# A change to a kernel

A Trainium2 kernel in raw Bass. Each change is traced through the code before it is run; then its result is given, and at the end why.

## The inputs

From the reference program:

~~~python
D_MODEL = 1024
BATCH = 1
SEQ = 512
DEPTH = 2
DEC_BATCH = 1
DEC_SEQ = 32
PAST_LEN = 1024
CHUNK = 64
Q_BLOCK = 128
MLA_HEADS = 8
MLA_D_NOPE = 64
MLA_D_ROPE = 32
MLA_D_V = 64
MLA_Q_RANK = 256
MLA_KV_RANK = 256
MLA_SCALE = (MLA_D_NOPE + MLA_D_ROPE) ** -0.5
ROPE_THETA = 10000.0
MASK_VALUE = -1e30
HG_HEADS = 4
HG_DK = 128
HG_DV = 128
LB_TINY = 1e-30
CM_CHUNK = 128
CM_GROUPS = 4
CM_WIDTH = 512
CM_GROUP_DIM = CM_WIDTH // CM_GROUPS
D_FF = -(-8 * D_MODEL // (3 * 256)) * 256
ALPHA = (2 * DEPTH) ** 0.25
BETA = (8 * DEPTH) ** -0.25
EPS = 1e-5
SPLIT_SIZES = (MLA_Q_RANK, MLA_KV_RANK, MLA_D_ROPE,
               HG_HEADS * HG_DK, HG_HEADS * HG_DK, HG_HEADS * HG_DV, HG_HEADS * HG_DV,
               CM_WIDTH, CM_WIDTH, D_MODEL, D_MODEL, D_MODEL)
D_IN = sum(SPLIT_SIZES)
kernel_name = "hybrid_mla_hgrn2_chunkmlp_stream_step"
~~~

The reference program's inputs, by name, type and shape:

~~~text
x_prompt: float32 [1, 512, 1024]
x_sample: float32 [1, 32, 1024]
cache_mla_ckv: float32 [2, 1, 1024, 256]
cache_mla_krope: float32 [2, 1, 1024, 32]
state_hgrn: float32 [2, 1, 4, 128, 128]
emb_ln_g: float32 [1024]
emb_ln_b: float32 [1024]
w_in: float32 [2, 1024, 6688]
q_norm_g: float32 [2, 256]
w_uq: float32 [2, 256, 768]
w_uk: float32 [2, 256, 8, 64]
kv_norm_g: float32 [2, 256]
w_uv: float32 [2, 256, 8, 64]
hg_lb: float32 [2, 512]
hg_norm_g: float32 [2, 4, 128]
cm_ln_g: float32 [2, 512]
cm_ln_b: float32 [2, 512]
cm_ws: float32 [2, 4, 128, 128]
cm_bs: float32 [2, 4, 128]
w_pa: float32 [2, 512, 1024]
w_pb: float32 [2, 512, 1024]
w_pc: float32 [2, 512, 1024]
w_o: float32 [2, 1024, 1024]
ln1_g: float32 [2, 1024]
ln1_b: float32 [2, 1024]
w_up: float32 [2, 1024, 5632]
w_down: float32 [2, 2816, 1024]
ln2_g: float32 [2, 1024]
ln2_b: float32 [2, 1024]
~~~

## The kernel

This version passes the check below. Parts that the changes do not touch are left out, as marked.

~~~python
from contextlib import ExitStack
import itertools
import numpy as np
import concourse.bass as bass
from concourse import mybir
F32 = mybir.dt.float32
F32R = mybir.dt.float32r
BF16 = mybir.dt.bfloat16
U8 = mybir.dt.uint8
ALU = mybir.AluOpType
ACT = mybir.ActivationFunctionType
AX = mybir.AxisListType
P = 128
DEPTH, D = 2, 1024
NP, NS = 512, 32
T = NP + NS
HALF = T // 2
PAST = 1024
KD = D // P
QR, KVR, ROPE, NOPE, HEADS, DV = 256, 256, 32, 64, 8, 64
QD = NOPE + ROPE
# ... lines 22 to 28 left out
POOL_LO = (1, 3, 5)
LEVELS = [1, 2, 4, 8, 16, 32, 64]
C_CKV, C_KR, C_HQ = QR, QR + KVR, QR + KVR + ROPE
C_HF, C_HI, C_HG, C_CU, C_CV, C_GATE = (C_HQ + 512 * i for i in range(1, 7))
# ... lines 33 to 38 stand in the diff
    units = [(0, None, 0)]
    for r in range(4):
        units += [(None, 2 * r, 0), (None, 2 * r, 1), (None, 2 * r + 1, 0)]
        units += [(r + 1, None, 0)] if r < 3 else []
        units += [(None, 2 * r + 1, 1)]
    return units
MB_UNITS = merge_b_units()
def unit_mb(u):
# ... lines 47 to 54 stand in the diff
        pair, c, part = unit_mb(n)
        if pair is not None:
            slots += [("query", n, 0, 4), ("query", n, 1, 4), ("keys", n, 0, 2)]
        else:
# ... lines 59 to 62 left out
    def at_slot(r, i):
        return next(j for j, slot in enumerate(slots) if slot[:3] == ("part", U_MB + 1 + 5 * r, 0)) + i
# ... lines 65 to 70 left out
    for r in range(4):
        rows_at = {}
        for i in range(8):
# ... lines 74 to 77 left out
            other("ACT", ends[first] + DUE["exp"], "exp", e)
            other("DVE", ends[first] + DUE["norm"], "norm", e)
            rows_at[i] = later(first, ROWS_LATER)
            tensor(rows_at[i], "rows", e)
            other("DVE", ends[rows_at[i]] + DUE["rows_out"], "rows_out", e)
        for c in range(4):
            slot = later(rows_at[2 * c + 1], VALUES_LATER)
            tensor(slot, "values", 4 * r + c)
            other("ACT", ends[slot] + DUE["heads_out"], "heads_out", 4 * r + c)
        slot = at_slot(r, 2)
        tensor(slot, "latent_q", r)
        other("ACT", ends[slot] + DUE["ql_out"], "ql_out", r)
        slot = at_slot(r, -5) if r else 2
        tensor(slot, "w_uk", r)
        other("ACT", ends[slot] + DUE["ukT_out"], "ukT_out", r)
# ... lines 93 to 99 stand in the diff
        if kind == "query":
            other("ACT", end + DUE["q_out"], "q_out", pair, k)
            other("DVE", end + DUE["rope"], "rope", pair, k)
            other("DVE", end + DUE["turn"], "turn", pair, k)
        elif kind == "keys":
            other("ACT", end + DUE["k_out"], "k_out", n, pair)
            if pair == 0:
                other("ACT", end + DUE["yb"], "yb_hi")
                other("DVE", end + DUE["yb"], "yb_lo")
        elif k == (3 if part else 7):
            if part:
                other("DVE", end + DUE["merge"], "merge", n, c)
            else:
                other("ACT", end + DUE["tanh"], "tanh", n, c)
# ... lines 114 to 158 left out
    for j, (kind, n, k) in enumerate(slots):
# ... lines 160 to 198 left out
def program(nc, A, OUT, ctx):
    def sb(name, shape, dt=F32):
        return ctx.enter_context(nc.sbuf_tensor(name, shape, dt))
# ... lines 202 to 226 left out
    def at_off(name, off, shape, dt=F32):
# ... lines 228 to 240 left out
    ckvh, ckvl = at_off("ckvh", 26112, [P, 2, T], F32R), at_off("ckvl", 30464, [P, 2, T], F32R)
# ... lines 242 to 256 left out
    krT = at_off("krT", 114176, [P, T])
# ... lines 258 to 260 left out
    qp, kp = at_off("qp", 51712, [P, 2, T]), at_off("kp", 60416, [P, 2, T])
# ... lines 262 to 266 left out
    qlat, qrs = at_off("qlat", 116352, [P, 2, HEADS * NS]), at_off("qrs", 118400, [P, HEADS * NS])
# ... lines 268 to 276 left out
    ring = ctx.enter_context(nc.psum_tensor("ring", [P, 2048], F32))
    bank = [ring[:, 512 * i:512 * i + 512] for i in range(4)]
    PER = {
        "w_hi": UNITS, "w_lo": UNITS, "w_used": UNITS,
# ... lines 281 to 284 left out
    for n in range(UNITS + 2):
        two = U_MB <= n < U_MA and unit_mb(n)[0] is not None
        count[n % RAW] += 32 if two else 16
        LOAD_AT.append(count[n % RAW])
# ... lines 289 to 296 stand in the diff
        "res_a": 8, "res_b": 8, "res_s": 16,
        "xu_col_hi": 1, "xu_col_lo": 1, "xu_hi": KD, "xu_lo": KD, "ln_r": 1, "ln_m": 1,
        "x_prod": KD, "x_norm": KD, "x_res": KD,
        "vec_load": 16 * 7, "cm_load": 16 * 4, "lb_done": 2,
# ... lines 301 to 304 left out
        "s_load": 16, "s_out": 32, "h_sq": 5, "h_rstd": 5, "h_stat": 3, "h_og": 5, "h_y": 2, "yb_hi": 4, "yb_lo": 4,
        "lat_sq": 2, "lat_stat": 4, "lat_rstd": 2, "lat_done": 2, "kr_done": 1,
        "lat_hi": 2, "lat_lo": 2, "ktm_out": 16 * 4,
        "q_tile": 8, "q_nope": 8, "q_rope": 8, "q_turned": 8, "uv_copy": 2, "uk_copy": 4, "ql_rope": 8,
        "a_max": 32, "a_bias": 32, "a_inv": 32, "a_prob": 32,
        "c_load": 32, "c_new": 3, "s_fill": 3, "s_fill2": 1, "s_max": 2, "s_bias": 2, "s_exp": 2, "s_inv": 2, "s_prob": 2,
# ... lines 311 to 326 left out
    def inc(name, times=1):
        if first_layer[0]:
            used[name] = used.get(name, 0) + times
        return S_(name), (16 if name in DMA_SEMS else 1)
    def at(name, layer, k):
        assert k + BEFORE.get(name, 0) > 0 or isinstance(layer, int) and layer > 0, name
        return S_(name), layer * PER[name] + (k + BEFORE.get(name, 0))
    def x_split(layer, k):
        which, k = k // KD, k % KD
        mine = [j for j in range(KD) if (j in POOL_LO) == (k in POOL_LO)]
        return at("x_lo_pool" if k in POOL_LO else "x_lo_dve", layer, len(mine) * which + mine.index(k) + 1)
# ... lines 338 to 344 stand in the diff
    BEFORE.update({"x_hi": KD, "x_lo_pool": len(POOL_LO), "x_lo_dve": KD - len(POOL_LO)})
    PRIMED = {"vector": ("tile_free0", "tile_free1", "w_lo", "cv_var", "cv_norm", "h_lo"), "tensor": ("w_used",)}
    for names in PRIMED.values():
# ... lines 348 to 351 left out
    def tile_view(t):
        return acc[t % 2][:, :].rearrange("p (b c) -> p b c", b=2)[:, :, 0:HALF]
    def flat_view(t):
        return acc[t % 2][:, 0:T].rearrange("p (b c) -> p b c", b=2)
    def wide_group(name):
        b = group_at[name] % 4
        return ring[:, 512 * b:512 * b + T].rearrange("p (b c) -> p b c", b=2)
    def mean_view(which):
        if which:
            return tile_view(tile_at["mean1"])
        b = group_at["mean00"] % 4
        return ring[:, 512 * b:512 * b + 1024].rearrange("p (b c) -> p b c", b=2)[:, :, 0:HALF]
    def up_view(t):
        return acc[t % 2][:, 2:1022].rearrange("p (b c) -> p b c", b=2)[:, :, 0:HALF]
# ... lines 366 to 369 left out
    def two(ap):
        return ap.rearrange("p (b c) -> p b c", b=2)
    def tile_freed(name, layer, i=0, per=0):
        t = tile_at[name]
        return at(f"tile_free{t % 2}", layer, t // 2 + 1 + (per // 2) * i)
    def tile_free(name, times=1):
        return inc(f"tile_free{tile_at[name] % 2}", times)
    def group_ready(name, layer):
        return at("group_ready", layer, group_at[name] + 1)
    def group_freed(name, layer):
        g = group_at[name]
        return at(f"group_free{g % 4}", layer, g // 4 + 1)
    def group_free(name):
        return inc(f"group_free{group_at[name] % 4}")
# ... lines 384 to 411 left out
    def passed(eng, name):
        eng.sem_inc(S_(f"{name}_passed"), 1)
# ... lines 414 to 429 left out
        def load(l, n, dst, src, i=0, per=0, first=True):
# ... lines 431 to 500 left out
    def _(pe):
        ngroup = [0]
        ntile = [0]
        def group(name, layer, pro=False):
            g = ngroup[0]
            ngroup[0] += 1
            group_at[name] = g
            if not (pro and g < 4):
                if pro:
                    pe.wait_ge(S_(f"group_free{g % 4}"), g // 4)
                else:
                    pe.wait_ge(*at(f"group_free{g % 4}", layer, g // 4))
            return bank[g % 4]
        def tile(name, layer, i=0, per=0):
            t = ntile[0]
            ntile[0] += 1
            tile_at[name] = t
            pe.wait_ge(*at(f"tile_free{t % 2}", layer, t // 2 + (per // 2) * i))
            return acc[t % 2]
        def unit_ready(layer, n, i=0, per=0):
# ... lines 521 to 528 left out
        def wide(dst, n, ks, hi, lo, k0=0, start=True, stop=True, kw=P, off=0, col=0, ready=None):
            w1, w2 = whi[n % 2], wlo[n % 2]
            last = None
            for a in range(ks):
                if ready:
                    pe.wait_ge(*ready(a))
                c = off + a * kw + col
                for q, (w, x) in enumerate(((w1, hi), (w1, lo), (w2, hi))):
                    for b in range(2):
                        last = pe.matmul(dst[:, b * 512:b * 512 + HALF], w[:, c:c + P],
                                         x[:, k0 + a, b * HALF:(b + 1) * HALF],
                                         start=start and a == 0 and q == 0, stop=stop and a == ks - 1 and q == 2)
            return last
        def token_major(layer, first, name):
            dsts = None
            for n in range(4):
# ... lines 545 to 559 left out
                last.then_inc(*inc("w_used"))
        def proj(layer, n, name):
            unit_ready(layer, n)
            dst = tile(name, layer)
            wide(dst, n, KD, xh, xl).then_inc(*inc("w_used"))
# ... lines 565 to 589 left out
        def mix(layer, c):
            g = group(f"mix{c}", layer)
            pe.wait_ge(*at("cv_done", layer, c + 1))
            if c == 0:
                for k in range(4):
                    pe.wait_ge(*group_freed(f"ws{k}", layer))
# ... lines 596 to 603 left out
        def tree_level(layer, v):
            if v == 0:
                pe.wait_ge(*tile_freed("hq3", layer))
# ... lines 607 to 639 left out
        def chunk_out(layer, c):
            g = group(f"o{c}", layer)
            w, q0 = (P, c * P) if c < 4 else (NS, NP)
            if c == 0:
                for k in range(4):
                    pe.wait_ge(*group_freed(f"tree7_{k}", layer))
            if c == 4:
                pe.wait_ge(*at("s_load", layer, 16))
            elif c > 0:
                pe.wait_ge(*group_freed(f"st{c - 1}", layer))
# ... lines 650 to 657 left out
        def chunk_state(layer, c):
            g = group(f"st{c}", layer)
            pe.wait_ge(*group_freed(f"kt{c}", layer))
# ... lines 661 to 698 left out
        def latents_to_rows(layer):
# ... lines 700 to 706 left out
            pe.wait_ge(*at("kr_done", layer, 1))
            g = group("krtm", layer)
            passed(pe, "pe")
            for c in range(5):
                t0 = c * P if c < 4 else T - P
                last = pe.transpose(g[:, c * P:(c + 1) * P - (P - ROPE)] if c < 4 else g[:, ROPE:2 * ROPE],
                                    krT[64:96, t0:t0 + P], ident[64:96, 64:96])
            last.then_inc(*inc("group_ready"))
        def head_queries(layer, n, r, j):
            if j == 0:
                unit_ready(layer, n)
                if r == 0:
                    pe.wait_ge(*at("lat_lo", layer, 2))
# ... lines 720 to 727 stand in the diff
            for k in range(2):
                last = pe.transpose(g[:, k * P:(k + 1) * P], ukf[:, k, :], ident)
            last.then_inc(*inc("group_ready"))
        def latent_q(layer, r):
            g = group(f"ql{r}", layer)
            pe.wait_ge(*group_freed(f"ukT{r}", layer))
            pe.wait_ge(*at("q_nope", layer, 2 * r + 2))
            for k in range(2):
                for j in range(2):
                    c = (2 * k + j) * NS
                    last = pe.matmul(g[:, c:c + NS], ukT[0:NOPE, j, k * P:(k + 1) * P], qp[0:NOPE, j, NP:T], start=True, stop=True)
            last.then_inc(*inc("group_ready"))
        def scores(layer, e):
            h, c = head_chunk(e)
# ... lines 742 to 751 stand in the diff
            g = group(f"t{e}", layer)
            pe.wait_ge(*at("a_prob", layer, e + 1))
            nk = (head_chunk(e)[1] + 1) * P
# ... lines 755 to 757 left out
        def attend(layer, p):
            r, c = divmod(p, 4)
            g = group(f"a{p}", layer)
            for j in range(2):
                pe.wait_ge(*group_freed(f"t{2 * p + j}", layer))
# ... lines 763 to 782 left out
        def sample_scores(layer, e):
            if e == 0:
                pe.wait_ge(*group_freed("ql3", layer))
                pe.wait_ge(*at("ql_rope", layer, 8))
                pe.wait_ge(*group_freed("crT1", layer))
                pe.wait_ge(*at("c_new", layer, 3))
            for c in range(3):
# ... lines 790 to 794 left out
                pe.matmul(g[:, 0:n], qrs[:, e * P:(e + 1) * P], krTs[:, ks], start=False, stop=True).then_inc(*inc("group_ready"))
# ... lines 796 to 803 left out
        def sample_values(layer, e):
            g = group(f"sol{e}", layer)
            for c in range(3):
                pe.wait_ge(*group_freed(f"st{e}_{c}T", layer))
# ... lines 808 to 812 left out
        def sample_heads(layer, e):
            g = group(f"sa{e}", layer)
            pe.wait_ge(*group_freed(f"sol{e}", layer))
# ... lines 816 to 821 left out
        def early_mean(layer, which, name):
            pe.wait_ge(*tile_freed(name, layer))
            for b in range(2):
                g = group(f"early{which}{b}", layer)
                pe.matmul(g[:, 0:HALF], ones_v, y[:, 0, b * HALF:(b + 1) * HALF], start=True, stop=True).then_inc(*inc("group_ready"))
# ... lines 827 to 844 left out
        def first_norm_mean(layer, b):
            g = group(f"mean0{b}", layer)
            pe.matmul(g[:, 0:HALF], ones_d, ysum[:, b * HALF:(b + 1) * HALF], start=True, stop=True).then_inc(*inc("group_ready"))
# ... lines 848 to 936 left out
        for name in PRIMED["tensor"]:
            pe.sem_inc(S_(name), 1)
        for l in layers():
# ... lines 940 to 957 left out
            for c in range(8):
# ... lines 959 to 965 left out
                wide(dst, n, 4, ych, ycl).then_inc(*inc("w_used"))
# ... lines 967 to 973 left out
            def with_steps(n, count, k0, dst, start, stop, steps):
                for k in range(count):
                    last = wide(dst, n, 1, xh, xl, k0=k0 + k, off=k * P, start=start and k == 0, stop=stop and k == count - 1)
                    if k == count - 1:
                        last.then_inc(*inc("w_used"))
# ... lines 979 to 1003 left out
            for n in range(2):
# ... lines 1005 to 1014 left out
                last.then_inc(*inc("w_used"))
            pe.wait_ge(*used_unit(l, U_UV + 1))
            pe.sem_inc(*inc("group_ready"))
# ... lines 1018 to 1021 left out
            for step, *arg in merge_b_order("PE"):
# ... lines 1023 to 1027 left out
                elif step == "part":
# ... lines 1029 to 1037 left out
                    if k == count - 1:
                        last.then_inc(*inc("w_used"))
# ... lines 1040 to 1049 left out
            for step, *arg in merge_a_order("PE"):
                if step == "part":
# ... lines 1052 to 1060 left out
                    if k == count - 1:
                        last.then_inc(*inc("w_used"))
# ... lines 1063 to 1117 left out
            with pe.Fori(1, KF // 2) as i:
                for j in range(4):
# ... lines 1120 to 1123 left out
                    last.then_inc(*inc("w_used", KF // 2 - 1))
            ntile[0] = t0 + 2 * KF
            for c in range(8):
                for j, (k0, kn) in enumerate(DOWN):
# ... lines 1128 to 1131 left out
                    if c == 0:
                        pe.wait_ge(*at("h_lo", l, k0 + kn))
                    wide(dst, n, kn, hh, hl, k0=k0, start=j == 0, stop=j == 2).then_inc(*inc("w_used"))
# ... lines 1135 to 1145 left out
    def _(act):
        def copy(dst, src):
            return act.activation(dst, src, ACT.Copy)
        def loaded(l, n, i=0, per=0):
            act.wait_ge(S_(f"load{n % RAW}"), l * PER[f"load{n % RAW}"] + (LOAD_AT[n] + 4 * per * i))
        def slot_free(l, n, i=0, per=0):
            act.wait_ge(*at("w_used", l, max(n - 1, 0) + per * i))
# ... lines 1153 to 1177 left out
        def next_hi(l, n):
            if n in (U_KR, U_KR + 1):
                hi_rope_key(l, n)
            elif U_MC <= n < U_CKV:
                hi_part(l, n, width=SLOT if (n - U_MC) % 2 == 0 else 4 * P)
            elif n in (U_UV, U_UV + 1):
                loaded(l, n)
                copy(uvr[:, n - U_UV, :], raw[n % RAW][:, 0:512]).then_inc(*inc("uv_copy"))
                hi_part(l, n, width=512)
            elif U_MB <= n < U_MA:
                pair, c, part = unit_mb(n)
                if pair is not None:
                    hi_pair(l, n, pair)
                else:
                    hi_part(l, n, width=SLOT if part == 0 else 4 * P)
            elif U_MA <= n < U_WO:
                hi_part(l, n, width=4 * P if unit_ma(n)[1] else SLOT)
            elif U_DN <= n < UNITS:
                hi_part(l, n, width=DOWN[(n - U_DN) % 3][1] * P)
            else:
                hi_part(l, n)
        def gate(l, name, n, k):
            act.wait_ge(*used_unit(l, n))
            if k >= 2:
                act.wait_ge(*tile_freed(f"p{name}{k - 2}", l))
            act.activation(two(gs[:, k % 2, :]), tile_view(tile_at[f"g{name}{k}"]), ACT.Sigmoid).then_inc(*tile_free(f"g{name}{k}"))
        def early_mean(l, which):
            for b in range(2):
                act.wait_ge(*group_ready(f"early{which}{b}", l))
                copy((gs[:, 0, :] if which else tmp[:, :])[:, b * HALF:(b + 1) * HALF], gbank(f"early{which}{b}")[:, 0:HALF]).then_inc(*group_free(f"early{which}{b}"))
# ... lines 1208 to 1221 left out
        def last_square(l, name):
            act.activation(small[:, 80:81], eps, ACT.Sqrt)
            act.wait_ge(*tile_freed(name, l))
# ... lines 1225 to 1228 left out
        def first_norm(l):
# ... lines 1230 to 1234 left out
            copy(two(rs[:, :]), wide_group("rstd0")).then_inc(*inc("ln_r"))
            act.wait_ge(*at("ln_r", l, 1))
            act.sem_inc(*group_free("rstd0"))
            act.sem_inc(*group_free("rest0"))
# ... lines 1239 to 1242 left out
        def rows_out(i):
# ... lines 1244 to 1257 left out
        def second_norm(l):
# ... lines 1259 to 1262 left out
            copy(two(tmp[:, :]), mean_view(1)).then_inc(*tile_free("mean1"))
# ... lines 1264 to 1301 left out
        for l in layers():
            for n in range(1, 4):
                next_hi(l, n + 1)
            for c in range(5):
# ... lines 1306 to 1308 left out
                else:
                    act.wait_ge(*used_unit(l, 3))
                    act.activation(vcm[:, c, :], acc[tile_at["cv4"] % 2][:, 0:512], ACT.Gelu).then_inc(*tile_free("cv4"))
            for k in range(4):
                next_hi(l, U_CU + k + 1)
                act.wait_ge(*used_unit(l, U_CU + k))
                act.activation(two(u[:, k, :]), tile_view(tile_at[f"cu{k}"]), ACT.Gelu).then_inc(*tile_free(f"cu{k}"))
# ... lines 1316 to 1320 left out
            for c in range(5):
# ... lines 1322 to 1324 left out
                else:
                    act.wait_ge(*used_unit(l, U_HI + 3))
                    copy(vhi[:, c, :], acc[tile_at["hi4"] % 2][:, 0:512]).then_inc(*tile_free("hi4"))
            for k in range(4):
# ... lines 1329 to 1331 left out
                act.activation(two(F[:, k, :]), tv, ACT.Sigmoid).then_inc(*inc("f_sig"))
                act.activation(two(K[:, k, :]), tv, ACT.Sigmoid, scale=-1.0).then_inc(*tile_free(f"hf{k}"))
            for k in range(4):
                next_hi(l, U_HQ + k + 1)
                act.wait_ge(*used_unit(l, U_HQ + k))
                copy(two(Q[:, k, :]), tile_view(tile_at[f"hq{k}"])).then_inc(*tile_free(f"hq{k}"))
            for k in range(4):
                next_hi(l, U_HG + k + 1)
                act.wait_ge(*used_unit(l, U_HG + k))
                act.activation(two(og[:, k, :]), tile_view(tile_at[f"hg{k}"]), ACT.Sigmoid).then_inc(*inc("og_sig"))
# ... lines 1342 to 1359 left out
            def latent_out(n, t, name, k):
                act.wait_ge(*used_unit(l, n))
                copy(two(t[:, k, :]), tile_view(tile_at[f"{name}{k}"])).then_inc(*tile_free(f"{name}{k}"))
            def latent_squares(which, t, name):
                for k in range(2):
                    act.wait_ge(*tile_freed(f"{name}{k}", l))
# ... lines 1366 to 1368 left out
            def latent_std(which):
                act.wait_ge(*at("lat_stat", l, 2 * which + 1))
                act.activation(small[:, L_STD + 5 * which:L_STD + 5 * which + 5], acc[tile_at[f"latn{which}"] % 2][:, 0:5],
                               ACT.Sqrt, bias=eps).then_inc(*tile_free(f"latn{which}"))
            def hgrn_squares(c):
                w, q0 = (P, c * P) if c < 4 else (NS, NP)
                act.wait_ge(*group_freed(f"o{c}", l))
# ... lines 1376 to 1408 left out
            copy(ckvh[:, :, :], ckvn[:, :, :]).then_inc(*inc("lat_hi"))
# ... lines 1410 to 1415 left out
            next_hi(l, U_UV + 1)
# ... lines 1417 to 1419 left out
            next_hi(l, U_MB)
# ... lines 1421 to 1424 left out
            act.wait_ge(*at("h_og", l, 5))
            act.wait_ge(*at("s_out", l, 32))
            for c in range(5):
# ... lines 1428 to 1433 stand in the diff
            copy(krtm[:, 4, :], gb_[:, 0, ROPE:2 * ROPE]).then_inc(*group_free("krtm"))
            def exps(e):
                nk = (head_chunk(e)[1] + 1) * P
# ... lines 1437 to 1441 left out
            def heads_out(p):
# ... lines 1443 to 1445 left out
            for step, *arg in merge_b_order("ACT"):
                if step == "hi":
                    next_hi(l, arg[0])
                elif step == "q_out":
# ... lines 1450 to 1452 left out
                        act.wait_ge(*group_ready(f"ql{pair - 1}", l))
                        act.wait_ge(*group_ready(f"s{8 * pair - 1}", l))
                    copy(two(qp[0:NOPE, j, :]), tile_view(tile_at[f"q{2 * pair + j}"])[0:NOPE]).then_inc(*inc("q_nope"))
# ... lines 1456 to 1464 stand in the diff
                        copy(ybh[:, h, :], o[:, h, :]).then_inc(*inc("yb_hi"))
                elif step == "tanh":
                    n, c = arg
                    act.wait_ge(*used_unit(l, n))
                    if c >= 2:
                        act.wait_ge(*tile_freed(f"pb{c - 2}", l))
                    act.activation(two(gs[:, c % 2, :]), tile_view(tile_at[f"gb{c}"]), ACT.Tanh, scale=0.5).then_inc(*tile_free(f"gb{c}"))
                elif step == "ukT_out":
                    pair, = arg
                    act.wait_ge(*group_ready(f"ukT{pair}", l))
                    for j in range(2):
                        ins = copy(ukT[0:NOPE, j, :], gbank(f"ukT{pair}")[64 * j:64 * j + 64, 0:KVR])
                    ins.then_inc(*group_free(f"ukT{pair}"))
                elif step == "ql_out":
# ... lines 1479 to 1495 left out
            def rope_keys():
                for h in range(2):
                    act.wait_ge(*group_ready(f"crT{h}", l))
                    act.wait_ge(*at("s_fill", l, 3))
# ... lines 1500 to 1525 left out
            for step, *arg in merge_a_order("ACT"):
                if step == "hi":
                    next_hi(l, arg[0])
                elif step == "tanh":
                    n, c = arg
                    act.wait_ge(*used_unit(l, n))
                    if c == 0:
                        act.wait_ge(*tile_freed("pb7", l))
                    act.activation(two(ga[:, c, :]), tile_view(tile_at[f"ga{c}"]), ACT.Tanh, scale=0.5).then_inc(*tile_free(f"ga{c}"))
                elif step == "keys_out":
                    cached_keys(*arg)
                elif step == "new_keys":
                    for k in range(2):
                        copy(ckvT[:, k, PAST:PAST + NS], ckvn[:, k, NP:T]).then_inc(*inc("c_new"))
                    act.wait_ge(*at("s_fill", l, 3))
                    copy(krTs[64:96, PAST:PAST + NS], krT[64:96, NP:T]).then_inc(*inc("c_new"))
# ... lines 1542 to 1553 left out
                elif step == "ya_hi":
                    if arg[0] == 0:
                        act.wait_ge(*group_freed("a15", l))
                        copy(yah[:, :, 0:NP], att[:, :, 0:NP]).then_inc(*inc("ya_hi"))
                    else:
                        act.wait_ge(*group_freed("sa1", l))
# ... lines 1560 to 1619 left out
    def _(dve):
# ... lines 1621 to 1629 left out
        def next_lo(l, n):
            if n in (U_KR, U_KR + 1):
                dve.wait_ge(*at("w_hi", l, n + 1))
                r = raw3(n, 4, ROPE)
                w, h = (t[n % 2][:, 0:512].rearrange("p (k c) -> p k c", c=P) for t in (wlo, whi))
                tt(w[:, :, 64:96], r, f32(h[:, :, 64:96]), ALU.subtract)
                negated_lo(w[:, :, 96:112], r[:, :, 16:32], f32(h[:, :, 96:112]))
                tt(w[:, :, 112:128], r[:, :, 0:16], f32(h[:, :, 112:128]), ALU.subtract).then_inc(*inc("w_lo"))
            elif U_MC <= n < U_CKV:
                lo_part(l, n, width=SLOT if (n - U_MC) % 2 == 0 else 4 * P)
            elif n in (U_UV, U_UV + 1):
                lo_part(l, n, width=512)
            elif U_MB <= n < U_MA:
                pair, c, part = unit_mb(n)
                if pair is None:
                    lo_part(l, n, width=SLOT if part == 0 else 4 * P)
                else:
                    dve.wait_ge(*at("w_hi", l, n + 1))
                    r = raw[n % RAW][:, 0:4 * QD].rearrange("p (k c) -> p k c", c=QD)
                    w, h = (t[n % 2][:, 0:4 * P].rearrange("p (k c) -> p k c", c=P) for t in (wlo, whi))
                    tt(w[:, :, 0:QD], r, f32(h[:, :, 0:QD]), ALU.subtract)
                    negated_lo(w[:, :, QD:QD + 16], r[:, :, NOPE + 16:QD], f32(h[:, :, QD:QD + 16]))
                    tt(w[:, :, QD + 16:P], r[:, :, NOPE:NOPE + 16], f32(h[:, :, QD + 16:P]), ALU.subtract)
                    tt(wlo[n % 2][:, 4 * P:6 * P], raw[n % RAW][:, 4 * QD:4 * QD + 2 * P], f32(whi[n % 2][:, 4 * P:6 * P]),
                       ALU.subtract).then_inc(*inc("w_lo"))
            elif U_MA <= n < U_WO:
                lo_part(l, n, width=4 * P if unit_ma(n)[1] else SLOT)
            elif U_DN <= n < UNITS:
                lo_part(l, n, width=DOWN[(n - U_DN) % 3][1] * P)
            else:
                lo_part(l, n)
# ... lines 1661 to 1676 left out
        def residual(l, which, k, name, used):
# ... lines 1678 to 1680 left out
            if k == 7:
                dve.wait_ge(*at("res_s", l, 8 * which + 7))
                tt(two(ysum[:, :]), two(ysum[:, :]), tile_view(tile_at[name]), ALU.add).then_inc(*inc("res_s"))
            tt(two(y[:, k, :]), two(y[:, k, :]), tile_view(tile_at[name]), ALU.add).then_inc(*tile_free(name))
            if 0 < k < 7:
                dve.wait_ge(*tile_freed(name, l))
# ... lines 1687 to 1693 left out
        def early_center(l, which, k):
            if k == 0:
                for b in range(2):
                    dve.wait_ge(*group_freed(f"early{which}{b}", l))
# ... lines 1698 to 1703 left out
        def norm_sums(l, which):
            dve.wait_ge(*group_ready(f"sums{which}", l))
            dve.tensor_copy(small[:, 81:86], gbank(f"sums{which}")[:, 0:5]).then_inc(*group_free(f"sums{which}"))
            dve.wait_ge(*group_freed(f"sums{which}", l))
            tt(small[:, 81:86], small[:, 81:86], small[:, 81:86], ALU.mult).then_inc(*inc("ln_square"))
        def norm_var(l, which):
# ... lines 1710 to 1712 left out
            dve.wait_ge(*group_freed(f"squares{which}", l))
            dve.sem_inc(*inc("ln_var"))
# ... lines 1715 to 1717 left out
        def first_norm(l):
# ... lines 1719 to 1725 left out
            dve.scalar_tensor_tensor(two(tmp[:, :]), mean_view(0), -1.0, two(rs[:, :]), ALU.mult, ALU.mult).then_inc(*inc("ln_m"))
            dve.wait_ge(*at("ln_m", l, 1))
            for name in ("mean00", "mean01"):
                dve.sem_inc(*group_free(name))
        def rows_out(i):
# ... lines 1731 to 1734 left out
        def last_norm(l):
            mean, mean_sq, stats = small[:, 81:86], small[:, 20:25], gbank("yStats")
            dve.wait_ge(*tile_freed("dn7", l))
# ... lines 1738 to 1760 left out
        def second_norm(l):
            def center(k):
                if k == 1:
                    dve.wait_ge(*tile_freed("mean1", l))
                tt(two(y[:, k, :]), two(y[:, k, :]), two(tmp[:, :]) if k else mean_view(1), ALU.subtract).then_inc(*inc("ln_exact"))
# ... lines 1766 to 1772 left out
            for k in range(KD):
# ... lines 1774 to 1778 left out
                if k == 7:
                    dve.wait_ge(*at("ln_scaled", l, KD))
                    dve.sem_inc(*tile_free("rstd1"))
# ... lines 1782 to 1791 left out
        for name in PRIMED["vector"]:
            dve.sem_inc(S_(name), 1)
# ... lines 1794 to 1812 left out
        for c in range(5):
# ... lines 1814 to 1816 left out
            if c == 1:
                dve.wait_ge(S_("pro_group"), 2)
                dve.tensor_copy(pcol[:, 0:16], bank[0][:, 0:16]).then_inc(S_("group_free0"), 1)
                dve.tensor_copy(lbcol[:, 0, :, :], bank[1][:, 16:24].rearrange("p (l h) -> p l h", l=DEPTH)).then_inc(S_("group_free1"), 1)
                dve.wait_ge(S_("group_free1"), 1)
# ... lines 1822 to 1826 left out
        dve.wait_ge(S_("group_free0"), 1)
# ... lines 1828 to 1850 left out
        for l in layers():
# ... lines 1852 to 1856 left out
            def cv_stats(c):
                if c < 4:
                    dve.wait_ge(*group_freed(f"cv{c}", l))
                else:
                    dve.wait_ge(*tile_freed("cv4", l))
# ... lines 1862 to 1874 left out
            def mixed(c):
# ... lines 1876 to 1883 left out
                dve.wait_ge(*group_freed(f"mix{c}", l))
# ... lines 1885 to 1893 left out
            def after_cu(k):
# ... lines 1895 to 1898 left out
                if k == 1:
# ... lines 1900 to 1903 left out
                    for g_ in range(4):
                        dve.wait_ge(*group_freed(f"ws{g_}", l))
# ... lines 1906 to 1917 left out
            def after_hf(k):
                dve.wait_ge(*at("f_sig", l, k + 1))
                dve.tensor_scalar(F[:, k, :], F[:, k, :], lbl[:, 0, k:k + 1], lbl[:, 1, k:k + 1], ALU.mult, ALU.add).then_inc(*inc("f_done"))
                dve.wait_ge(*tile_freed(f"hf{k}", l))
# ... lines 1922 to 1924 left out
            dve.wait_ge(*tile_freed("cu3", l))
            projections(U_HQ, 4, mixed)
            def after_hg(k):
# ... lines 1928 to 1930 left out
                dve.scalar_tensor_tensor(two(og[:, k, :]), two(og[:, k, :]), vcol[:, V_HGG + k:V_HGG + k + 1],
                                         tile_view(tile_at[f"hg{k}"]), ALU.mult, ALU.mult).then_inc(*tile_free(f"hg{k}"))
# ... lines 1933 to 1936 left out
            def level_select(v, c):
# ... lines 1938 to 1946 left out
                elif v > 5:
                    mm = LEVELS[v - 1]
                    g3 = gbank(name)[:, 0:HH * 64].rearrange("p (h n) -> p h n", h=HH)
                    dve.wait_ge(*group_freed(f"tree{v - 1}_{c}", l))
# ... lines 1951 to 1955 left out
                else:
# ... lines 1957 to 1961 left out
                    dve.wait_ge(*group_freed(f"tree{v - 1}_{c}", l))
# ... lines 1963 to 1984 left out
            for c in range(8):
# ... lines 1986 to 1990 left out
                dve.wait_ge(*tile_freed(f"gc{c}", l))
                dve.wait_ge(*used_unit(l, U_MC + 2 * c + 1))
                tt(two(m[:, c, :]), two(gs[:, c % 2, :]), tile_view(tile_at[f"pc{c}"]), ALU.mult).then_inc(*tile_free(f"pc{c}"))
            def state_after(c):
# ... lines 1995 to 1999 left out
                if c < 4:
                    dve.wait_ge(*group_freed(f"st{c - 1}", l))
# ... lines 2002 to 2008 left out
            def latent_recip(which):
                dve.wait_ge(*tile_freed(f"latn{which}", l))
                dve.reciprocal(small[:, L_RSTD + 5 * which:L_RSTD + 5 * which + 5],
                               small[:, L_STD + 5 * which:L_STD + 5 * which + 5]).then_inc(*inc("lat_rstd"))
            def latent(which, t, gcol):
# ... lines 2014 to 2017 left out
                ins.then_inc(*tile_free(f"latr{which}"))
                dve.wait_ge(*tile_freed(f"latr{which}", l))
                dve.sem_inc(*inc("lat_done"))
            def latent_lo(which, lo, t, hi):
                dve.wait_ge(*at("lat_hi", l, which + 1))
                tt(lo[:, :, :], t[:, :, :], f32(hi[:, :, :]), ALU.subtract).then_inc(*inc("lat_lo"))
            def rope_key():
                dve.wait_ge(*used_unit(l, U_KR + 1))
                kv_ = tile_view(tile_at["kr"])
                tt(two(krT[64:96, :]), kv_[64:96], two(rot[64:96, :]), ALU.mult)
                tt(two(tmp[64:96, :]), kv_[96:128], two(rot[96:128, :]), ALU.mult).then_inc(*tile_free("kr"))
                dve.wait_ge(*tile_freed("kr", l))
                tt(krT[64:96, :], krT[64:96, :], tmp[64:96, :], ALU.add).then_inc(*inc("kr_done"))
            def tokens_of(t, c):
                return t[:, :, c * P:(c + 1) * P] if c < 4 else t[:, :, NP:T]
            def hgrn_gate(c):
                dve.wait_ge(*at("h_sq", l, c + 1))
                tt(tokens_of(o, c), tokens_of(o, c), tokens_of(og, c), ALU.mult).then_inc(*inc("h_og"))
            def hgrn_recip(c):
                dve.wait_ge(*group_freed(f"hn{c}", l))
                dve.reciprocal(small[:, H_RSTD + HH * c:H_RSTD + HH * c + HH],
                               small[:, H_STD + HH * c:H_STD + HH * c + HH]).then_inc(*inc("h_rstd"))
            def hgrn_scale(i):
                dve.wait_ge(*at("h_stat", l, i + 1))
                for c in HR_CHUNKS[i]:
                    dve.wait_ge(*at("h_og", l, c + 1))
# ... lines 2044 to 2046 left out
                    ins.then_inc(*(tile_free(f"hr{i}") if c == HR_CHUNKS[i][-1] else inc("h_y")))
# ... lines 2048 to 2060 left out
            next_lo(l, U_KR + 1)
            state_after(3)
            hgrn_scale(0)
            latent_lo(0, ckvl, ckvn, ckvh)
            hgrn_gate(2)
            hgrn_recip(2)
            hgrn_gate(3)
            next_lo(l, U_UV)
            latent_recip(1)
            rope_key()
            state_after(4)
            next_lo(l, U_UV + 1)
            hgrn_recip(3)
            latent(1, cqn, V_QG)
# ... lines 2075 to 2082 stand in the diff
                dve.wait_ge(*group_ready(f"s{e}", l))
                if e >= 2:
                    dve.wait_ge(*at("a_bias", l, e - 1))
                dve.tensor_reduce(small[:, 50 + e % 2:51 + e % 2], gbank(f"s{e}")[:, 0:nk], AX.X, ALU.max).then_inc(*inc("a_max"))
                dve.wait_ge(*at("a_max", l, e + 1))
                if e >= 4:
                    dve.wait_ge(*group_freed(f"s{e - 4}", l))
                dve.tensor_scalar(small[:, 36 + e % 4:37 + e % 4], small[:, 50 + e % 2:51 + e % 2], -SCALE, None, ALU.mult).then_inc(*inc("a_bias"))
            def normalise(e):
                nk = (head_chunk(e)[1] + 1) * P
                dve.wait_ge(*group_freed(f"s{e}", l))
# ... lines 2094 to 2104 left out
            for step, *arg in merge_b_order("DVE"):
                if step == "lo":
                    next_lo(l, arg[0])
                elif step == "rope":
                    pair, j = arg
                    h = 2 * pair + j
                    qv = tile_view(tile_at[f"q{h}"])
# ... lines 2112 to 2115 left out
                    tt(two(qp[64:96, j, :]), qv[64:96], two(rot[64:96, :]), ALU.mult).then_inc(*inc("q_rope"))
                    if h > 0:
                        dve.wait_ge(*at("q_turned", l, h))
                    dve.wait_ge(*at("q_nope", l, h + 1))
                    tt(two(tmp[64:96, :]), qv[96:128], two(rot[96:128, :]), ALU.mult).then_inc(*tile_free(f"q{h}"))
                elif step == "turn":
                    pair, j = arg
# ... lines 2123 to 2133 stand in the diff
                    for h in range(HH):
                        dve.wait_ge(*at("yb_hi", l, h + 1))
                        tt(ybl[:, h, :], o[:, h, :], f32(ybh[:, h, :]), ALU.subtract).then_inc(*inc("yb_lo"))
                elif step == "merge":
                    n, c = arg
                    dve.wait_ge(*tile_freed(f"gb{c}", l))
                    dve.wait_ge(*used_unit(l, n))
                    dve.scalar_tensor_tensor(two(gs[:, c % 2, :]), two(gs[:, c % 2, :]), 1.0, tile_view(tile_at[f"pb{c}"]),
                                             ALU.add, ALU.mult).then_inc(*inc("mrg_t"))
                    dve.wait_ge(*at("mrg_t", l, c + 1))
                    dve.scalar_tensor_tensor(m[:, c, :], gs[:, c % 2, :], 0.5, m[:, c, :], ALU.mult, ALU.add).then_inc(*tile_free(f"pb{c}"))
                elif step == "max":
                    maxima(*arg)
                elif step == "norm":
# ... lines 2148 to 2151 left out
            dve.memset(krTs[:, :], 0.0).then_inc(*inc("s_fill"))
            dve.wait_ge(*at("ktm_out", l, 64))
            dve.memset(ps[:, PAST:PAST + 96], MASKED).then_inc(*inc("s_fill"))
            def sample_max(e):
                for c in range(3):
                    dve.wait_ge(*group_freed(f"ss{e}{c}", l))
                dve.wait_ge(*(at("s_fill", l, 3) if e == 0 else at("s_fill2", l, 1)))
# ... lines 2159 to 2169 left out
            for step, *arg in merge_a_order("DVE"):
# ... lines 2171 to 2183 left out
                elif step == "merge":
                    n, k = arg
                    dve.wait_ge(*tile_freed(f"ga{k}", l))
                    dve.wait_ge(*used_unit(l, n))
                    dve.scalar_tensor_tensor(two(ga[:, k, :]), two(ga[:, k, :]), 1.0, tile_view(tile_at[f"pa{k}"]),
                                             ALU.add, ALU.mult).then_inc(*tile_free(f"pa{k}"))
                    dve.wait_ge(*tile_freed(f"pa{k}", l))
# ... lines 2191 to 2209 left out
            def up_normalised(j, f, i, times):
                t, col = tile_at[f"up{j}"], UP_COL + 2 * (j % 2)
                dst = gs[:, j % 2, :]
                dve.wait_ge(*at("w_used", l, U_UP + j + 1 + 4 * i))
# ... lines 2214 to 2216 left out
                tt(two(dst), up_view(t), two(rs[:, :]), ALU.mult).then_inc(*tile_free(f"up{j}", times))
                dve.wait_ge(*tile_freed(f"up{j}", l, i, 4))
# ... lines 2219 to 2265 left out
    def _(pool):
# ... lines 2267 to 2284 left out
        for l in layers():
# ... lines 2286 to 2297 left out
            pool.wait_ge(*group_freed("st3", l))
# ... lines 2299 to 2303 left out
            pool.wait_ge(*group_freed("st4", l))
            passed(pool, "pool")
            pool.dma_start(OUT["st_s"][l, 0].rearrange("h k v -> k h v"), S[:, 0, :, :]).then_inc(S_("s_out"), 16)
            pool.wait_ge(*at("h_og", l, 5))
            pool.wait_ge(*group_ready("hn4", l))
            passed(pool, "pool")
            for j in range(2):
                pool.dma_start(qp[96:100, j, :], A["mask_rows"][0]).then_inc(S_("mask_rows"), 16)
                pool.dma_start(kp[96:100, j, :], A["mask_rows"][1]).then_inc(S_("mask_rows"), 16)
# ... lines 2313 to 2317 left out
            pool.wait_ge(*group_freed("krtm", l))
# ... lines 2319 to 2365 left out
~~~

## The check

Each version is built for the chip and then run in the instruction-level simulator with its race detector on. The run must end, and the outputs must be finite and agree with the reference within bounds. A version can fail by a data race, a semaphore race, a deadlock, NaN or inf, wrong values, a read of memory that it has not written, or a refusal by the build. The simulator fills memory that was never written with NaN and refuses most reads of bytes that still belong to an earlier tile.

## Change 1, to the kernel above

~~~diff
--- before.py
+++ after.py
@@ -33,6 +33,7 @@
 RAW = 4
 SLOT = 8 * P
 U_CV, U_CU, U_HI, U_HF, U_HQ, U_HG, U_MC, U_CKV, U_CQ, U_KR = 0, 4, 8, 12, 16, 20, 24, 40, 42, 44
+RING_KEYS = (0, 1)
 U_UV, U_MB, U_MA, U_WO, U_UP, U_DN, UNITS = 46, 48, 68, 84, 92, 136, 160
 DOWN = [(0, 8), (8, 8), (16, 6)]
 def merge_b_units():
@@ -47,8 +48,8 @@
     return MB_UNITS[u - U_MB]
 SCORES_AT = [(0, 1, 3, 5, 8, 11, 14, 17)] * 3 + [(0, 1, 3, 5, 7, 9, 11, 13)]
 ROWS_LATER, VALUES_LATER = 8, 3
-DUE = {"max": 1.2, "exp": 2.3, "norm": 3.6, "rows_out": 0.6, "heads_out": 1.4, "tanh": 0.3, "merge": 0.5, "q_out": 0.2, "k_out": 0.2,
-       "rope": 0.2, "turn": 2.2, "ukT_out": 0.6, "ql_out": 0.8, "lo": 1.5, "lo_pair": 2.0, "yb": 1.5}
+DUE = {"max": 1.2, "exp": 2.3, "norm": 3.6, "rows_out": 0.6, "heads_out": 1.4, "tanh": 0.3, "merge": 0.5, "q_out": 0.2, "k_out": -0.1,
+       "rope": 0.2, "turn": 2.2, "ukT_out": 0.6, "ql_out": 0.8, "lo": 1.5, "lo_pair": 2.0, "yb": 3}
 def merge_b_order(engine):
     slots = []
     for n in range(U_MB, U_MA):
@@ -93,7 +94,7 @@
     for j, (kind, n, k, parts) in enumerate(slots):
         start, end = ends[j] - parts, ends[j]
         pair, c, part = unit_mb(n)
-        if k == 0 and kind != "keys":
+        if k == 0 and kind != "keys" and n > U_MB:
             paired = n + 1 < U_MA and unit_mb(n + 1)[0] is not None
             other("ACT", start, "hi", n + 1)
             other("DVE", start + DUE["lo_pair" if paired else "lo"], "lo", n + 1)
@@ -289,8 +290,8 @@
     for s in range(RAW):
         PER[f"load{s}"] = count[s] - (16 if s < 2 else 0)
     PER.update({
-        "tile_free0": 0, "tile_free1": 0, "group_ready": 212,
-        "group_free0": 53, "group_free1": 53, "group_free2": 53, "group_free3": 53,
+        "tile_free0": 0, "tile_free1": 0, "group_ready": 216,
+        "group_free0": 54, "group_free1": 54, "group_free2": 54, "group_free3": 54,
         "x_hi": KD, "x_lo_pool": len(POOL_LO), "x_lo_dve": KD - len(POOL_LO), "ln_biased": KD,
         "ln_ahead": 2, "ln_stat": 2, "ln_centered": 14, "ln_exact": 8, "ln_square": 2, "ln_var": 2, "ln_std": 2, "ln_sq": 16, "sq_sum": 12,
         "ln_rstd": 2, "ln_scaled": 8,
@@ -338,7 +339,7 @@
     DMA_SEMS = {"mask_rows", "load0", "load1", "load2", "load3", "vec_load", "cm_load", "s_load", "s_out", "ktm_out",
                 "c_load", "v_out", "xin_load", "y_out", "const_load", "xv_load"}
     tile_at, group_at = {}, {}
-    TILES = 152
+    TILES = 150
     PER["tile_free0"], PER["tile_free1"] = (TILES + 1) // 2, TILES // 2
     GROUPS = PER["group_ready"]
     PRO_GROUPS = 12
@@ -720,8 +721,18 @@
             dst = tile(f"q{2 * r + j}", layer)
             wide(dst, n, 2, cqh, cql, kw=2 * P, col=j * P).then_inc(*inc("q_tile"))
         def head_keys(layer, n, r):
-            dst = tile(f"k{r}", layer)
-            wide(dst, n, 2, ckvh, ckvl, off=4 * P).then_inc(*inc("w_used"))
+            if r in RING_KEYS:
+                group(f"k{r}", layer)
+                group(f"k{r}_half", layer)
+                b = group_at[f"k{r}"] % 4
+                assert b < 3
+                dst = ring[:, 512 * b:512 * b + 1024]
+            else:
+                dst = tile(f"k{r}", layer)
+            last = wide(dst, n, 1, ckvh, ckvl, off=4 * P, stop=False)
+            if r in RING_KEYS:
+                last.then_inc(inc("group_ready", 2)[0], 2)
+            wide(dst, n, 1, ckvh, ckvl, k0=1, off=5 * P, start=False).then_inc(*inc("w_used"))
         def w_uk_turned(layer, r):
             g = group(f"ukT{r}", layer)
             pe.wait_ge(*at("uk_copy", layer, r + 1))
@@ -742,10 +753,11 @@
             j, nk = h % 2, (c + 1) * P
             g = group(f"s{e}", layer)
             if e % 8 == 0:
-                pe.wait_ge(*tile_freed(f"k{h // 2}", layer))
-                pe.wait_ge(*at("ql_rope", layer, h + 2))
+                pe.wait_ge(*(group_freed(f"k{h // 2}_half", layer) if h // 2 in RING_KEYS else tile_freed(f"k{h // 2}", layer)))
                 if e == 0:
                     pe.wait_ge(*at("mask_rows", layer, 64))
+            if e % 8 < 2:
+                pe.wait_ge(*at("ql_rope", layer, h + 1))
             pe.matmul(g[:, 0:nk], qp[0:QD + 4, j, c * P:(c + 1) * P], kp[0:QD + 4, j, 0:nk], start=True,
                       stop=True).then_inc(*inc("group_ready"))
         def probs_to_rows(layer, e):
@@ -1428,6 +1440,8 @@
                 act.wait_ge(*group_ready(f"ktm{c}", l))
                 dst = ktm[:, c, :] if c < 4 else ctm[:, 8, :]
                 copy(dst, gbank(f"ktm{c}")[:, 0:KVR]).then_inc(*group_free(f"ktm{c}"))
+                if c == 1:
+                    next_hi(l, U_MB + 1)
             act.wait_ge(*group_ready("krtm", l))
             gb_ = gbank("krtm")[:, :].rearrange("p (c s) -> p c s", c=4)
             copy(krtm[:, 0:4, :], gb_[:, :, 0:ROPE])
@@ -1456,9 +1470,15 @@
                 elif step == "k_out":
                     n, pair = arg
                     act.wait_ge(*used_unit(l, n))
-                    kv_ = tile_view(tile_at[f"k{pair}"])
+                    kv_ = wide_group(f"k{pair}") if pair in RING_KEYS else tile_view(tile_at[f"k{pair}"])
                     copy(two(kp[0:NOPE, 0, :]), kv_[0:NOPE])
-                    copy(two(kp[0:NOPE, 1, :]), kv_[NOPE:P]).then_inc(*tile_free(f"k{pair}"))
+                    last = copy(two(kp[0:NOPE, 1, :]), kv_[NOPE:P])
+                    if pair in RING_KEYS:
+                        last.then_inc(*group_free(f"k{pair}"))
+                        act.wait_ge(*group_freed(f"k{pair}", l))
+                        act.sem_inc(*group_free(f"k{pair}_half"))
+                    else:
+                        last.then_inc(*tile_free(f"k{pair}"))
                 elif step == "yb_hi":
                     act.wait_ge(*tile_freed("hr2", l))
                     for h in range(HH):
@@ -2075,8 +2095,14 @@
             latent_lo(1, cql, cqn, cqh)
             next_lo(l, U_MB)
             hgrn_gate(4)
+            dve.wait_ge(*at("kr_done", l, 1))
+            dve.wait_ge(*at("h_og", l, 5))
+            for j in range(2):
+                dve.tensor_copy(kp[64:96, j, :], krT[64:96, :])
+            dve.memset(qrs[:, :], 0.0).then_inc(*inc("s_fill"))
+            hgrn_recip(4)
             hgrn_scale(1)
-            hgrn_recip(4)
+            next_lo(l, U_MB + 1)
             hgrn_scale(2)
             def maxima(e):
                 nk = (head_chunk(e)[1] + 1) * P
@@ -2123,11 +2149,8 @@
                     h = 2 * pair + j
                     dve.wait_ge(*tile_freed(f"q{h}", l))
                     tt(qp[64:96, j, :], qp[64:96, j, :], tmp[64:96, :], ALU.add).then_inc(*inc("q_turned"))
-                    if pair == 0:
-                        dve.tensor_copy(kp[64:96, j, :], krT[64:96, :])
-                        if j == 0:
-                            dve.memset(qrs[:, :], 0.0).then_inc(*inc("s_fill"))
-                            dve.wait_ge(*at("s_fill", l, 1))
+                    if h == 0:
+                        dve.wait_ge(*at("s_fill", l, 1))
                     dve.wait_ge(*at("q_turned", l, h + 1))
                     dve.tensor_copy(qrs[64:96, h * NS:(h + 1) * NS], qp[64:96, j, NP:T]).then_inc(*inc("ql_rope"))
                 elif step == "yb_lo":
~~~

### Trace

1. Hunks in order.
 - `RING_KEYS = (0, 1)`: pairs 0 and 1 of the keys are sent to the ring.
 - `DUE`: `k_out` goes to -0.1 and `yb` to 3, so the ACT and DVE step order changes.
 - `n > U_MB`: the hi/lo steps for unit U_MB+1 leave the merge order.
 - `group_ready` 212 to 216, each `group_free` 53 to 54, `TILES` 152 to 150.
 - `head_keys`: two ring groups instead of a tile, and the product is split in two.
 - `scores`: waits on `k{r}_half` and `ql_rope`.
 - ACT: `next_hi(l, U_MB + 1)` after ktm1; `k_out` reads `wide_group`.
 - DVE: the kp copies and the qrs memset move ahead of `hgrn_recip(4)`; `next_lo(l, U_MB + 1)` is placed after `hgrn_scale(1)`; the turn step loses those writes.

2. Counts. Pairs 0 and 1 each call `group` twice, so 4 groups are added: 212 + 4 = 216, and 216 / 4 = 54 per bank. Two tiles leave: 152 - 2 = 150, still even, so 75 per parity. `inc("group_ready", 2)[0], 2` raises the semaphore by 2 once per ring pair, which matches the two groups. The constants agree.

3. Bank reservation. `group(f"k{r}")` and `group(f"k{r}_half")` are consecutive, so they take g and g+1. `assert b < 3` keeps them adjacent in `ring`. Whether g % 4 is 3 depends on group counts in lines left out; no verdict rests on it. Each `group` call waits for its own bank to be freed.

4. The split product. First call: `wide(dst, n, 1, ..., off=4 * P, stop=False)` uses k0=0, weight columns 512..639, with start on q == 0. Second: `k0=1, off=5 * P, start=False`, weight columns 640..767. The old call with ks=2 used c = off + a*128, that is 512 and 640. The operands are equal. Start is issued once per half, and the halves lie in different banks, so neither clears the other's written bits. `group_ready` fires after the first half, but is anyone released too early? `k_out` waits `used_unit(l, n)`, and `w_used` is on the last matmul of the second call. That closes it.

5. Where does PE write, and where does ACT read? `wide` writes `dst[:, b * 512:b * 512 + HALF]` with HALF = 272. With `dst = ring[:, 512 * b:512 * b + 1024]`, and bank index B, the writes land on ring columns 512B..512B+271 (tokens 0..271) and 512B+512..512B+783 (tokens 272..543).
 ACT reads `wide_group(f"k{pair}")`, which is `ring[:, 512 * b:512 * b + T].rearrange("p (b c) -> p b c", b=2)`, T = 544. That is a contiguous run: half 0 is columns 512B..512B+271, half 1 is 512B+272..512B+543.
 For B = 0: PE fills 0..271 and 512..783; ACT reads 0..271 and 272..543. Half 0 agrees. Half 1 does not: tokens 272..511 come from columns 272..511, which this product never wrote, and tokens 512..543 come from columns 512..543, which hold tokens 272..303.
 Could `wide_group` be a two-bank view? `mean_view(0)` is the view that spans 1024 columns and takes `[:, :, 0:HALF]` in each 512; `wide_group` takes only T columns, so the mismatch stands.

6. What stale content is read? `start=True` clears written bits, not data, over the whole bank, as the Trainium skill's PSUM page states; columns 272..511 keep what an earlier ring group left. Full-width earlier use is partly in lines left out, but scores with nk = 512, for instance, fill a whole bank, and `krtm` reads out near column 416. The residue is most likely finite values of an earlier group. `ring` is a single raw tensor, not a pool of tiles, so no tile ownership is visible to refuse the read.

7. Effect. `copy(two(kp[0:NOPE, 0, :]), kv_[0:NOPE])` and the second copy put wrong no-position keys into kp for tokens 272..511. `scores` uses `kp[0:QD + 4, j, 0:nk]`; chunk c = 2 has nk = 384 and c = 3 has nk = 512. So heads 0..3 get wrong scores for prompt queries 256 onward, in both layers. Chunks 0 and 1 (nk 128, 256) are unaffected. The softmax stays finite with finite residue, most likely, and the prompt outputs move well away from the reference.

8. Release of the ring banks. The second copy increments `group_free` for k; ACT waits for it, then increments k_half. Columns of both banks are read before both frees. `scores` at e = 0 waits `group_freed("k0_half")`, so it also sees kp written. Closed.

9. The `ql_rope` waits. Before: h+2 at e % 8 == 0. Now h+1 at e % 8 < 2. If e and e+1 carry heads 2r and 2r+1, they wait 2r+1 and 2r+2: each head waits for its own turn step. `head_chunk` is left out; its use with `j = h % 2` fits this.

10. Moved DVE writes. kp[64:96] needs krT: `kr_done` is waited for. The qrs memset is still the first `s_fill` increment, and three remain in all. The `h == 0` wait on `s_fill` 1 precedes the first qrs write, and since pair 0 is the first, every later write follows. PE reaches kp through `ql_rope`, which is after that wait.
 Is the earlier kp write safe against former tenants of those bytes? Pool waits both `h_og` 5 and `group_ready("hn4")` before its kp rows, while DVE now waits only `h_og` 5, with `hgrn_recip(4)` after the copies. If PE reads hn4's squares from kp bytes, this is a race. The address of those squares is left out, so this stays open as a secondary risk.

11. Unit U_MB+1. ACT's hi after ktm1 precedes DVE's `next_lo(l, U_MB + 1)` in dependency: lo waits `w_hi` n+1. ACT there needs `h_og` 5, which `hgrn_gate(4)` gives earlier on DVE. DVE has already passed `hgrn_gate(4)`, so this pair makes no cycle. The other side, ktm's PE ordering against hr1, is in lines left out. The buffer whi[n % 2] needs U_UV+1 used, and `slot_free` covers it with w_used of n-1 units, if called there.

12. Weighing. Step 5 is certain on every schedule: the key view read by ACT is not the layout PE wrote. The risk in step 10 is only possible. A refusal by the simulator of the read of cleared columns is also possible but less likely than plain stale values. The forecast is finite but wrong prompt outputs.

Verdict before the run: it gives wrong values (chance of passing: 4 in 100).

### Result

The version produced NaN or inf.

~~~text
NonfiniteError: dt.float32@ring_set+512:[[2048, 128], [1, 512]]_acted has 1792 nonfinite elements, 2.734375%
~~~

## Trying a fix

Step 5 found the fault. The message names `ring` from column 512, one 512-column bank, likely a score group whose keys were copied from columns that the product never wrote. `k_out` needs the 1024-column view cut to `HALF` per bank.

~~~diff
--- before.py
+++ after.py
@@ -1471,5 +1471,9 @@
                     n, pair = arg
                     act.wait_ge(*used_unit(l, n))
-                    kv_ = wide_group(f"k{pair}") if pair in RING_KEYS else tile_view(tile_at[f"k{pair}"])
+                    if pair in RING_KEYS:
+                        kb = group_at[f"k{pair}"] % 4
+                        kv_ = ring[:, 512 * kb:512 * kb + 1024].rearrange("p (b c) -> p b c", b=2)[:, :, 0:HALF]
+                    else:
+                        kv_ = tile_view(tile_at[f"k{pair}"])
                     copy(two(kp[0:NOPE, 0, :]), kv_[0:NOPE])
                     last = copy(two(kp[0:NOPE, 1, :]), kv_[NOPE:P])
~~~

The view takes columns 0 to 271 of each bank, exactly what `wide` writes, so all 544 tokens of `kp` come from the product. Both banks stay reserved until the copies end, and no count changes. The remaining risk is the early write of `kp` rows 64 to 95, guarded by `h_og` but not by `hn4`, whose operands' address is left out. The matching counts and waits outweigh it. Chance of passing: 87 in 100.

The patched version passed the check.

The run confirms that the keys now pass the check with both ring banks, the split product and the moved writes kept. It says nothing of a chip, on which the patched version was not run. The patch cures the fault and gives up nothing of the change. That the bank held a score group with wrong keys rests on likelihood, as the try says. No second place with this slip is printed.

## Why change 1 failed

The rule is that a reader of PSUM must use the column layout of its writer: `wide` puts each half of 272 tokens at the start of its own 512-column bank. Before the change, `k_out` read through `tile_view`, which takes the same columns that `wide` wrote into the tile. By the code's arithmetic a chip would be harmed: it too would take the keys from wrong columns, with or without NaN (not run).

The trace in hindsight. Step 5 found the cause exactly. Step 7 went wrong: "The softmax stays finite with finite residue". Step 6 had cited scores with nk = 512: pair 0's `k_out` precedes the layer's first scores, which wait for `k0_half`, but pair 1's comes after pair 0's scores, so even in the first layer a score group can have filled its bank, masked scores of about -1e30 included.

Several printed ring reads of earlier steps are narrow: 0:HH * 64, 0:KVR, `krtm` up to column 416. Other groups are in lines left out, so what the columns held was not known. How large the residue could be was a live question: keys of about -1e30 make scores so large that the rounding of the bias, `-SCALE` times the maximum, can leave a huge positive argument to the Exp, here in chunk 3. Step 7 asked only whether the residue was finite, not how large it was, and step 12 named as alternatives only step 10's risk and a refused read, omitting NaN or inf.

The open risk in step 10 concerns `kp` writes that the patched version also has; that run passed, which settles nothing for a chip.

To carry over. When a matmul result moves to another place in PSUM, compare the reader's view with the writer's columns; if it reaches columns that the product does not write, ask what wrote them before, if anything did, and how large it can be, before calling the residue harmless.
